# A change to a kernel

A Trainium2 kernel in raw Bass. Each change is traced through the code before it is run; then its result is given, and at the end why.

## The inputs

From the reference program:

~~~python
D_MODEL = 1024
BATCH = 1
SEQ = 256
DEPTH = 2
N_META = 16
EPS = 1e-6
SSD_D_INNER = 2 * D_MODEL
SSD_HEAD_DIM = 64
SSD_HEADS = SSD_D_INNER // SSD_HEAD_DIM
SSD_GROUPS = 8
SSD_HPG = SSD_HEADS // SSD_GROUPS
SSD_STATE = 128
SSD_CONV = 4
SSD_CHUNK = 128
SSD_CONV_DIM = SSD_D_INNER + 2 * SSD_GROUPS * SSD_STATE
SSD_IN_DIM = SSD_D_INNER + SSD_CONV_DIM + SSD_HEADS
MLA_HEADS = 16
MLA_NOPE = 64
MLA_ROPE = 32
MLA_V = 64
MLA_QK = MLA_NOPE + MLA_ROPE
MLA_Q_RANK = 384
MLA_KV_RANK = 256
MLA_IN_DIM = MLA_Q_RANK + MLA_KV_RANK + MLA_ROPE
ROPE_THETA = 10000.0
ATTN_BLOCK = 128
D_FF = 4 * D_MODEL
N_SSD_LAYERS = (DEPTH + 1) // 2
N_MLA_LAYERS = DEPTH // 2
N_MEM = 256
RMS_EPS = 1e-6
N_SUBNORMS = 6
ML_HEADS = 4
ML_QK_DIM = D_MODEL // 2 // ML_HEADS
ML_V_DIM = D_MODEL // ML_HEADS
ML_CHUNK = 64
ML_GATE_CAP = 15.0
ML_IN_WIDTH = 2 * ML_HEADS * ML_QK_DIM + 2 * D_MODEL + 2 * ML_HEADS
SB_HEADS = 16
SB_HEAD_DIM = D_MODEL // SB_HEADS
SB_BLOCK = 128
XA_HEADS = 4
def setup_inputs(seed=0):
    out = dict(first_inputs(seed))
    for name, value in second_inputs(seed + 1).items():
        if name != "x":
            out[name + "_2"] = value
    return out
def setup_inputs(seed=0):
    import zlib
    import numpy as np
    out = dict(_drawn_inputs(seed))
    spreads = {}
    factors = {'ssd_norm': 2.672,
     'mla_q_a_norm': 8.0,
     'mla_kv_a_norm': 8.0,
     'mla_q_norm': 8.0,
     'mla_k_norm': 8.0,
     'mem_norm_gain_2': 28.159,
     'ml_head_gain_2': 51.136,
     'norm_gains_2': 4.818}
    for name, (base, spread) in spreads.items():
        noise = np.random.default_rng([zlib.crc32(name.encode()), seed]).standard_normal(out[name].shape)
        drawn = base * np.exp(spread * noise) if base else spread * noise
        out[name] = __import__('jax').numpy.asarray(drawn.astype(out[name].dtype))
    for name, factor in factors.items():
        out[name] = (out[name] * factor).astype(out[name].dtype)
    return out
~~~

## The kernel

This version passes the check below. Parts that the changes do not touch are left out, as marked.

~~~python
from contextlib import ExitStack
import concourse.bass as bass
from concourse import mybir
ALU = mybir.AluOpType
ACT = mybir.ActivationFunctionType
AX = mybir.AxisListType
F32 = mybir.dt.float32
F32R = mybir.dt.float32r
T1 = 272
T2 = 256
NMETA = 16
TILES = [(0, 16), (16, 128), (144, 128)]
QUART = [(0, 6), (6, 6), (12, 5), (17, 5)]
COLS = {}
_at = 0
for _n, _w in [("eps", 1), ("one", 1), ("lnmix", 16), ("ones", 128), ("ident", 128), ("tri", 128), ("convw", 128),
               ("convb", 32), ("dtb", 1), ("alog", 1), ("ssdd", 16), ("ssdn", 16), ("lnmlp", 16),
               ("ntge", 128), ("nones", 128),
               ("m384", 384), ("s384", 384), ("n384", 384), ("msk2", 272), ("sel", 31),
               ("cos", 272), ("sin", 272), ("onerow", 256),
               ("qan", 3), ("kvan", 2), ("qn", 1), ("kn", 1), ("memn", 8), ("ng", 96), ("gatb", 1),
               ("hg", 8)]:
    COLS[_n] = (_at, _w)
    _at += _w
NCOL = _at
NFIRST = COLS["ntge"][0]
WSHAPE = {
# ... lines 28 to 35 left out
NRAW = 4
NWS = 4
LEAD = 3
LEAD_LO = 2
class Program:
    def __init__(self, sem):
        self.sem = sem
        self.queues = {e: [] for e in ("pe", "act", "dve", "pool", "sp")}
        self.seen = {e: {} for e in self.queues}
        self.stage("init")
    def stage(self, name):
        self.cur = {e: [self.sem(f"{e}_{name}"), 0] for e in ("pe", "act", "dve", "pool")}
# ... lines 48 to 62 left out
def waiting(s, n):
    return lambda eng: eng.wait_ge(s, n)
def counting(fn, s):
    return lambda eng: fn(eng).then_inc(s, 1)
def flat(ws):
    for w in ws:
        if w is None:
            continue
        if isinstance(w, list):
            yield from flat(w)
        else:
            yield w
class Slot:
    def __init__(self, ap):
        self.ap = ap
        self.free = []
        self.tok = None
class Ring:
    def __init__(self, aps):
        self.slots = [Slot(a) for a in aps]
        self.n = 0
    def next(self):
        s = self.slots[self.n % len(self.slots)]
        self.n += 1
        return s
def build_program(nc, cpack, xin, memin, W, out, plan, record):
    with ExitStack() as ctx:
        tag = "plan_" if plan is None else ""
        def sb(name, shape, dt=F32):
            return ctx.enter_context(nc.sbuf_tensor(tag + name, shape, dt))
        def sem(name):
            return ctx.enter_context(nc.semaphore(tag + name))
        P = Program(sem)
        cp = sb("cp", [128, NCOL])
        def cc(name, i=0, w=None, p0=0, p1=128):
            a, full = COLS[name]
            return cp[p0:p1, a + i:a + i + (full - i if w is None else w)]
        X = sb("X", [128, 8, T1])
        HNH = sb("HNH", [128, 8, T1], F32R)
        HNL = sb("HNL", [128, 8, T1], F32R)
        ASH = sb("ASH", [128, 16, T1], F32R)
        ASL = sb("ASL", [128, 16, T1], F32R)
        RAW = sb("RAW", [128, NRAW, 1024])
        WH = sb("WH", [128, NWS, 1024], F32R)
        WL = sb("WL", [128, NWS, 1024], F32R)
        SCR = sb("SCR", [128, 16128])
        Rbuf = sb("Rbuf", [128, 8, T1])
        SQ = sb("SQ", [128, 4, T1])
        TMP = sb("TMP", [128, 8, T1])
        banks = [ctx.enter_context(nc.psum_tensor(f"{tag}pb{i}", [128, 512], F32)) for i in range(8)]
        dring = Ring(banks[0:3])
        aring = Ring(banks[3:7])
        nring = Ring(banks[7:8])
# ... lines 116 to 121 left out
        def mm(o, l, r, start, stop, waits=(), inc=True, skip=False):
            return P.do("pe", lambda e: e.matmul(o, l, r, start=start, stop=stop, skip_group_check=skip), waits, inc)
        def tp(o, i, waits=(), inc=True):
            n = i.shape[0]
            idn = cc("ident", 0, n, 0, n)
            return P.do("pe", lambda e: e.transpose(o, i, idn), waits, inc)
        def act(o, i, f, waits=(), scale=1.0, bias=0.0, accum=None):
            if f == ACT.Tanh:
                tables("exp_and_others")
            if accum is None:
                return P.do("act", lambda e: e.activation(o, i, f, bias=bias, scale=scale), waits)
            return P.do("act", lambda e: e.activation(o, i, f, bias=bias, scale=scale, accum_out=accum), waits)
        def tt(eng, o, a, b, op, waits=()):
            return P.do(eng, lambda e: e.tensor_tensor(o, a, b, op), waits)
        def ts(eng, o, a, s1, op0, s2=None, op1=None, waits=()):
            if op1 is None:
                return P.do(eng, lambda e: e.tensor_scalar(o, a, s1, None, op0), waits)
            return P.do(eng, lambda e: e.tensor_scalar(o, a, s1, s2, op0, op1), waits)
        def stt(eng, o, a, s, b, op0, op1, waits=()):
            return P.do(eng, lambda e: e.scalar_tensor_tensor(out=o, in0=a, scalar=s, in1=b, op0=op0, op1=op1), waits)
        def copy(eng, o, a, waits=()):
            if eng == "act":
                return act(o, a, ACT.Copy, waits)
            return P.do(eng, lambda e: e.tensor_copy(o, a), waits)
        def recip(o, a, waits=()):
            return P.do("dve", lambda e: e.reciprocal(o, a), waits)
        def red(o, a, op, negate, waits=()):
            return P.do("dve", lambda e: e.tensor_reduce(o, a, AX.X, op, negate=negate), waits)
        def mset(eng, o, v, waits=()):
            return P.do(eng, lambda e: e.memset(o, v), waits)
        def bc(ap, n):
            return ap.unsqueeze(1).broadcast_to([ap.shape[0], n, ap.shape[1]])
        def bl(ap, n):
            return ap.unsqueeze(2).broadcast_to([ap.shape[0], ap.shape[1], n])
# ... lines 156 to 159 left out
        def dma(o, i, s, waits=()):
            P.do("sp", lambda e: e.dma_start(o, i).then_inc(s, 16), waits, inc=False)
# ... lines 162 to 166 left out
        def tables(name):
            if aset[0] != name:
                aset[0] = name
                P.queues["act"].append(lambda e: e.preload_act_table_set(name))
        LOGS = "natural_log_exp_and_others"
# ... lines 172 to 175 left out
        def load(i):
            name, r, m = plan[i]
            kc = WSHAPE[name][2]
            w = [split_tok[i - NRAW]] if i >= NRAW else []
            dma(RAW[:, i % NRAW, 0:kc * 128], W[name][r, m], s_raw[i % NRAW], w)
        def high_part(i):
            n = WSHAPE[plan[i][0]][2] * 128
            raw = RAW[:, i % NRAW, 0:n]
            wh = WH[:, i % NWS, 0:n]
            t = act(wh, raw, ACT.Copy, [(s_raw[i % NRAW], 16 * (i // NRAW + 1)),
                                        used_tok[i - NWS] if i >= NWS else None])
            hi_tok[i] = t
        def low_part(i):
            n = WSHAPE[plan[i][0]][2] * 128
            raw = RAW[:, i % NRAW, 0:n]
            wh = WH[:, i % NWS, 0:n]
            wl = WL[:, i % NWS, 0:n]
            split_tok[i] = tt("dve", wl, raw, wh.bitcast(F32), ALU.subtract, [hi_tok[i]])
        def piece(name, r, m):
# ... lines 195 to 201 left out
            if i == 1:
                dma(cp[:, NFIRST:], cpack[:, NFIRST:], s_in[1])
            while st["hi"] < min(i + LEAD + 1, len(plan)) or st["lo"] < min(i + LEAD_LO + 1, len(plan)):
                while st["load"] < len(plan) and (st["load"] < NRAW or st["load"] - NRAW in split_tok):
                    load(st["load"])
                    st["load"] += 1
                if st["hi"] < min(i + LEAD + 1, len(plan)) and st["hi"] < st["load"]:
                    high_part(st["hi"])
                    st["hi"] += 1
# ... lines 211 to 213 left out
            return i
        def block(name, m, xs, T, rows=(0,)):
            b = dring.next()
            o = b.ap[:, 0:T]
            n = 0
            for r in rows:
                i = piece(name, r, m)
                kc = WSHAPE[name][2]
                for k in range(kc):
                    xh, xl, tx = xs[n]
                    w = [b.free if n == 0 else None, split_tok[i] if k == 0 else None, tx]
                    s = i % NWS
                    wh = WH[:, s, k * 128:(k + 1) * 128]
                    wl = WL[:, s, k * 128:(k + 1) * 128]
                    n += 1
                    mm(o, wh, xh, n == 1, False, w, inc=False)
                    mm(o, wh, xl, False, False, inc=False)
                    t = mm(o, wl, xh, False, n == len(xs), inc=(k == kc - 1))
                used_tok[i] = t
            b.tok = t
            return b
        def split_x(src, g, h, l, waits, lo_eng="dve"):
            if g is None:
                t = act(h, src, ACT.Copy, waits)
                return tt(lo_eng, l, src, h.bitcast(F32), ALU.subtract, [t] + list(waits))
            t = act(h, src, ACT.Copy, waits, scale=g)
            return stt(lo_eng, l, src, g, h.bitcast(F32), ALU.mult, ALU.subtract, [t] + list(waits))
        class Sums:
            def __init__(self, T, ahead=True):
                if ahead:
                    tables(LOGS)
                self.T, self.b, self.n, self.pend, self.tok = T, nring.next(), 0, [], None
            def feed(self, a, tok):
                q = SQring.next()
                p = a.shape[0]
                t = act(q.ap[0:p, 0:self.T], a, ACT.Square, [tok, q.free])
                self.pend.append((q, p, t))
                if len(self.pend) > 2:
                    self.product(False)
            def product(self, last):
                q, p, t = self.pend.pop(0)
                self.tok = mm(self.b.ap[:, 0:self.T], cc("ones", 0, 128, 0, p), q.ap[0:p, 0:self.T],
                              self.n == 0, last, [t, self.b.free if self.n == 0 else None])
                q.free = [self.tok]
                self.n += 1
            def table(self, D, ring=Rring):
                while self.pend:
                    self.product(len(self.pend) == 1)
                r = ring.next()
                ra = r.ap[:, 0:self.T]
                tables(LOGS)
                t = act(ra, self.b.ap[:, 0:self.T], ACT.Ln, [self.tok, r.free, t_cp], scale=1.0 / D, bias=cc("eps"))
                r.tok = act(ra, ra, ACT.Exp, [t], scale=-0.5)
                self.r, self.D = r, D
            def refined(self):
                r = self.r
                r.tok = newton(r.ap[:, 0:self.T], self.b.ap[:, 0:self.T], self.D, r.tok)
                self.b.free = [r.tok]
                return r
            def end(self, D, ring=Rring):
                self.table(D, ring)
                return self.refined()
        def inv_rms(chunks, D, T, ring=Rring):
            sums = Sums(T)
            for a, tok in chunks:
                sums.feed(a, tok)
            return sums.end(D, ring)
        def newton(r, ss, D, t, dst=None):
            w = tring.next()
            wa = w.ap[0:r.shape[0], 0:r.shape[1]]
            t = stt("dve", wa, ss, 1e-6 * D, r, ALU.add, ALU.mult, [t, w.free])
            t = stt("dve", wa, wa, -0.5 / D, r, ALU.mult, ALU.mult, [t])
            t = stt("dve", r if dst is None else dst, wa, 1.5, r, ALU.add, ALU.mult, [t])
            w.free = [t]
            return t
        xt = [(s_x[c // 2], 16) for c in range(8)]
        hn = {"free": []}
        class NormIn:
            def __init__(self, gname, gi, t0, T):
                self.g, self.t0, self.T, self.xs, self.owed, self.sums = (gname, gi), t0, T, [], None, Sums(T)
            def feed(self, c):
                gname, gi = self.g
                x = X[:, c, self.t0:self.t0 + self.T]
                h, l = HNH[:, c, 0:self.T], HNL[:, c, 0:self.T]
                g = cc(gname, gi * 8 + c, 1)
                w = [xt[c], t_cp, hn["free"]]
                t = act(h, x, ACT.Copy, w, scale=g)
                self.sums.feed(x, xt[c])
                self.low()
                self.owed = (x, g, h, l, t, w)
            def low(self):
                if self.owed:
                    x, g, h, l, t, w = self.owed
                    self.owed = None
                    t = stt("dve", l, x, g, h.bitcast(F32), ALU.mult, ALU.subtract, [t] + w)
                    self.xs.append((h, l, t))
            def start(self, name, m):
                self.low()
                self.first = ((name, m), block(name, m, self.xs, self.T))
                return self.xs, self.sums.end(1024, Lring)
            def block(self, name, m):
                if self.first and self.first[0] == (name, m):
                    b = self.first[1]
                    self.first = None
                    return b
                return block(name, m, self.xs, self.T)
        def half_tanh(u, T, tok):
            e = tring.next()
            return e, act(e.ap[:, 0:T], u, ACT.Tanh, [tok, e.free])
        def run(coros, of=None):
            for c in list(coros):
                if next(c, "end") == "end":
                    (coros if of is None else of).remove(c)
        def finish(coros):
            while coros:
                run(coros)
        scr_free = [[]]
        P.stage("ssd")
        at = [0]
        def carve(*shape):
            n = 1
            for s in shape:
                n *= s
            a = SCR[:, at[0]:at[0] + n]
            at[0] += n
            assert at[0] <= 16128, at[0]
            if len(shape) == 2:
                return a.rearrange("p (a b) -> p a b", b=shape[1])
            if len(shape) == 3:
                return a.rearrange("p (a b c) -> p a b c", b=shape[1], c=shape[2])
            return a
        U = carve(2, T1 + 3)
        G6 = carve(3, 6, T1)
        YB = carve(2, 2, T1)
        dtT = carve(6, T1)
        dtk = carve(3, 32)
        adk = carve(3, 32)
        acs = carve(3, 32)
        dte = carve(2, 32)
        dec = carve(32)
        aex = carve(1)
        cbm = carve(2, 128)
        xdt = carve(2, 256)
        xdd = carve(2, 256)
        btk = carve(2, 128)
        EE = carve(2, 512)
        CE = carve(512)
        STA = carve(2, 256)
        ni = NormIn("lnmix", 0, 0, T1)
        for c in range(8):
            ni.feed(c)
        xs, R = ni.start("dt", 0)
        Rt = R.ap[:, 0:T1]
        t_pad = mset("pool", U[:, :, 0:3], 0.0)
        t_pad = ts("pool", cc("convw"), cc("convw"), 0.5, ALU.mult, waits=[t_cp])
        t_pad = ts("pool", cc("convb"), cc("convb"), 0.5, ALU.mult)
        b = ni.block("dt", 0)
        u = dtT[0:32, 0, :]
        t = tt("dve", u, b.ap[0:32, 0:T1], Rt[0:32, :], ALU.mult, [b.tok, R.tok])
        b.free = [t]
        t = ts("dve", u, u, cc("dtb", 0, 1, 0, 32), ALU.add, waits=[t, t_cp])
        t = act(dtT[0:32, 1, :], u, ACT.Abs, [t])
        t = act(dtT[0:32, 1, :], dtT[0:32, 1, :], ACT.Exp, [t], scale=-1.0)
        t1 = act(dtT[0:32, 2, :], dtT[0:32, 1, :], ACT.Ln, [t], bias=cc("one", 0, 1, 0, 32))
        t2 = ts("dve", dtT[0:32, 3, :], dtT[0:32, 1, :], 1.0, ALU.add, waits=[t])
        t3 = stt("dve", dtT[0:32, 4, :], dtT[0:32, 3, :], -1.0, dtT[0:32, 1, :], ALU.add, ALU.subtract, [t2, t1])
        t4 = recip(dtT[0:32, 3, :], dtT[0:32, 3, :], [t3])
        t5 = tt("dve", dtT[0:32, 4, :], dtT[0:32, 4, :], dtT[0:32, 3, :], ALU.mult, [t4])
        t6 = stt("dve", dtT[0:32, 2, :], u, 0.0, dtT[0:32, 2, :], ALU.max, ALU.add, [t1, t5])
        t_dt = tt("dve", dtT[0:32, 0, :], dtT[0:32, 2, :], dtT[0:32, 4, :], ALU.subtract, [t6])
        t_ae = act(aex[0:32, :], cc("alog", 0, 1, 0, 32), ACT.Exp, [t_cp])
        t_adt = ts("dve", dtT[0:32, 5, :], dtT[0:32, 0, :], aex[0:32, 0:1], ALU.mult, -1.0, ALU.mult,
                   [t_dt, t_ae])
        def dt_core():
            b = aring.next()
            for i, (o, L) in enumerate(TILES):
                tp(b.ap[0:L, 64 * i:64 * i + 32], dtT[0:32, 0, o:o + L], [t_adt, b.free], inc=False)
# ... lines 391 to 395 left out
            yield
            b = aring.next()
            for i, (o, L) in enumerate(TILES):
                mm(b.ap[0:L, 64 * i:64 * i + 32], cc("tri", 0, L, 0, L), adk[0:L, i, :], True, True,
# ... lines 400 to 417 left out
        def silu_to(dst, u, T, tok, w):
            e, t = half_tanh(u, T, tok)
            t = stt("dve", dst, e.ap[:, 0:T], 1.0, u, ALU.add, ALU.mult, [t, w])
            e.free = [t]
            return t
        late = []
        def conv_block(ch, b, dst, w):
            j = nU[0] % 2
            nU[0] += 1
            t = tt("dve", U[:, j, 3:3 + T1], b.ap[:, 0:T1], Rt, ALU.mult, [b.tok, R.tok, ufree[j], t_pad])
            b.free = [t]
            v = tring.next()
            va = v.ap[:, 0:T1]
            t = act(va, U[:, j, 3:3 + T1], ACT.Identity, [t, v.free], scale=cc("convw", 96 + ch, 1),
                    bias=cc("convb", ch, 1))
            return v, t, (ch, j)
        def taps(v, t, cu):
            if cu:
                ch, j = cu
                va = v.ap[:, 0:T1]
                for k in range(3):
                    t = stt("dve", va, U[:, j, k:k + T1], cc("convw", 32 * k + ch, 1), va, ALU.mult, ALU.add, [t])
                ufree[j] = [t]
            return t
# ... lines 442 to 488 left out
            def weigh(i):
                o, L = TILES[i]
                q = (3 * g + i) % 2
                E4 = EE[:, q, :].rearrange("p (h l) -> p h l", h=4)
                tm = tt("dve", E4[0:L, :, 0:L], E4[0:L, :, 0:L], bc(cbm[0:L, q, 0:L], 4), ALU.mult,
                        [prep[i][0], prep[i][4]])
                s_free["cbm"][q] = [tm]
                prep[i][0] = tm
# ... lines 497 to 587 left out
        def silu_end(v, e, te, dst, w, gtok, j):
            gtok[j] = stt("dve", dst, e.ap[:, 0:T1], 1.0, v.ap[:, 0:T1], ALU.add, ALU.mult, [te, w])
            e.free = v.free = [gtok[j]]
        coros = [dt_core()]
        fresh = []
        def ripen(keep=1):
            if late:
                silu_end(*late.pop())
            if len(fresh) > keep:
                v, t, cu, dst, w, gt_, j = fresh.pop(0)
                t = taps(v, t, cu)
                e, te = half_tanh(v.ap[:, 0:T1], T1, t)
                late.append((v, e, te, dst, w, gt_, j))
        for g in range(8):
            s = g % 2
            u = g % 3
            G = G6[:, u]
# ... lines 605 to 623 left out
        R.free = [gtok[5]]
        def down_to_x(name, xs, T, t0, rows=(0,), scale=None, ni=None, between=None):
            for m in range(8):
                if between:
# ... lines 628 to 648 left out
        ni = NormIn("lnmlp", 0, 0, T1)
        t = down_to_x("ssdo", ax, T1, 0, rows=(1,), ni=ni)
        for c in range(16):
            as_free[c] = [t]
        def mlp(layer, ni, nxt):
            P.stage(f"mlp{layer}")
            xs, R = ni.start(f"up{layer}", 0)
            up_ni = ni
            R2 = Lring.next()
            R2.tok = tt("dve", R2.ap[:, 0:T1], R.ap[:, 0:T1], R.ap[:, 0:T1], ALU.mult, [R.tok, R2.free])
            R.free = [R2.tok]
            toks = [None] * 16
            def up(q):
                for j in range(8):
                    b = up_ni.block(f"up{layer}", 8 * q + j)
                    c = (q % 2) * 8 + j
                    v = tring.next()
                    va = v.ap[:, 0:T1]
                    t = act(va, b.ap[:, 0:T1], ACT.Relu, [b.tok, v.free])
                    b.free = [t]
                    t = tt("pool", va, va, va, ALU.mult, [t])
                    toks[c] = split_x(va, None, ASH[:, c, 0:T1], ASL[:, c, 0:T1], [t, as_free[c]])
                    v.free = [toks[c]]
                hn["free"] = [b.tok]
            def down(q, ni=None):
                ax = [(ASH[:, c, 0:T1], ASL[:, c, 0:T1], toks[c]) for c in range((q % 2) * 8, (q % 2) * 8 + 8)]
                t = down_to_x(f"down{layer}", ax, T1, 0, rows=(q,), scale=R2, ni=ni)
                for c in range((q % 2) * 8, (q % 2) * 8 + 8):
                    as_free[c] = [t]
            up(0)
            up(1)
            down(0)
            up(2)
            down(1)
            up(3)
            down(2)
            ni = NormIn(*nxt)
            down(3, ni)
            return ni
        for e in ("pe", "act", "dve", "pool"):
            P.queues[e].append(waiting(s_in[1], 16))
        ni = mlp(0, ni, ("lnmix", 1, 0, T1))
# ... lines 691 to 701 left out
        xs, R = ni.start("mlain", 0)
# ... lines 703 to 714 left out
        R.free = [t]
# ... lines 716 to 721 left out
        def column_sums(b, c, q, p, first, last, waits, inc):
            for i, o in enumerate((0, 16, 144)):
                t = mm(b.ap[:, c + i:c + i + 1], q[0:p, o:o + 128], cc("ones", 0, 1, 0, p), first, last,
                       waits, inc=inc and i == 2)
            return t
        RC = carve(16)
# ... lines 728 to 741 left out
        b.free = [t]
# ... lines 743 to 749 left out
        v.free = [t_kpr]
# ... lines 751 to 753 left out
        def v_core(c, s, tv):
            b = aring.next()
            for i, (o, L) in enumerate(TILES):
                t = tp(b.ap[0:L, 128 * i:128 * i + 128], vT[:, s, o:o + L], [tv, b.free], inc=(i == 2))
            vfree[s] = [t]
            for i, (o, L) in enumerate(TILES):
                t2 = copy("dve", vtk[0:L, i, 128 * c:128 * c + 128], b.ap[0:L, 128 * i:128 * i + 128], [t])
            b.free = [t2]
            vtok.append(t2)
            yield
        ksum = {}
        def k_core(h, t_n):
            q = SQring.next()
            t = act(q.ap[0:64, 0:T1], Kt[0:64, h, :], ACT.Square, [t_n, q.free])
            yield
            if h == 0:
                ksum["b"] = nring.next()
                mm(ksum["b"].ap[0:16, 0:T1], cc("ones", 0, 16, 64, 96), kpr[64:96, 1, :], True, False,
                   [t_ksq, ksum["b"].free], inc=False)
            t = mm(ksum["b"].ap[0:16, 0:T1], cc("sel", 15 - h, 16, 0, 64), q.ap[0:64, 0:T1], False, h == 15, [t])
            q.free = [t]
            ksum["t"] = t
# ... lines 776 to 791 left out
        Rkv.free = [tn]
        finish(coros)
        RK = carve(T1)
# ... lines 795 to 798 left out
        b.free = [t_rk]
        SC = 96 ** -0.5
# ... lines 801 to 803 left out
        PB = TMP
        obank = {}
        SS = carve(2, 432)
        PT = carve(2, 656)
        MX = carve(2, 12)
        sfree = [[], []]
        pfree = [[], []]
        RH = carve(3, 16)
        t_mx = mset("pool", MX[:, :, 4:5], 1.0, done)
        def q_core(h, s, bq, tq):
            u = h % 3
            Q = Qt[:, u, :]
            v = tring.next()
            t = stt("dve", Q[0:96, :], bq.ap[0:96, 0:T1], cc("qn", 0, 1, 0, 96), cc("cos", 0, T1, 0, 96), ALU.mult,
                    ALU.mult, [tq, qfree[u]])
            t2 = stt("dve", v.ap[64:96, 0:T1], bq.ap[96:128, 0:T1], cc("qn", 0, 1, 96, 128),
                     cc("sin", 0, T1, 96, 128), ALU.mult, ALU.mult, [v.free])
            q = SQring.next()
            tsq = act(q.ap[0:96, 0:T1], bq.ap[0:96, 0:T1], ACT.Square, [t2, q.free])
            bq.free = [tsq]
            tn = tt("dve", Q[64:96, :], Q[64:96, :], v.ap[64:96, 0:T1], ALU.add, [t, t2])
            v.free = [tn]
            bk = aring.next()
            t = mm(bk.ap[0:96, 0:T1], cc("ident", h, 1, 0, 16).broadcast_to([16, 96]), RK[0:16, :], True, True,
                   [t_rk, bk.free])
            t1 = stt("dve", Kt[0:64, h, :], Kt[0:64, h, :], cc("kn", 0, 1, 0, 64), bk.ap[0:64, 0:T1], ALU.mult,
                     ALU.mult, [t])
            t2 = tt("dve", Kt[64:96, h, :], kpr[64:96, 0, :], bk.ap[64:96, 0:T1], ALU.mult, [t_kpr])
            bk.free = [t2]
            ktok[h] = [t1, t2]
            yield
            b = aring.next()
            t = column_sums(b, 0, q.ap, 96, True, True, [tsq, b.free], True)
            q.free = [t]
            r = RH[:, u, :]
            t = tt("dve", r[:, 0:3], b.ap[:, 0:3], RC[:, 3:6], ALU.mult, [t, t_rc])
            b.free = [t]
            t = act(r[:, 3:6], r[:, 0:3], ACT.Ln, [t], scale=1.0 / 96, bias=cc("eps"))
            t = act(r[:, 3:6], r[:, 3:6], ACT.Exp, [t], scale=-0.5)
            yield
            t = newton(r[:, 3:6], r[:, 0:3], 96, t)
            t_rh = stt("dve", r[:, 6:9], r[:, 3:6], SC, RC[:, 0:3], ALU.mult, ALU.mult, [t])
            K = Kt[:, h, :]
            ba = aring.next()
            mm(ba.ap[0:16, 0:16], Q[0:96, 0:16], K[0:96, 0:16], True, True, [tn, ktok[h], ba.free], inc=False)
            ta = mm(ba.ap[:, 16:160], Q[0:96, 16:144], K[0:96, 0:144], True, True)
            bb = aring.next()
            tb = mm(bb.ap[:, 0:272], Q[0:96, 144:272], K[0:96, 0:272], True, True, [bb.free])
            qfree[u] = [tb]
            S = SS[:, s, :]
            M = MX[:, s, :]
# ... lines 855 to 857 left out
            tr = []
            for n, Lq, c0, w, bk, k0, msk in segs:
                t = stt("dve", S[0:Lq, c0:c0 + w], bk.ap[0:Lq, k0:k0 + w], RH[0:Lq, u, 6 + n:7 + n], msk, ALU.mult,
                        ALU.add, [ta, tb, sfree[s], t_rh])
                bk.free = [t]
                t = red(M[0:Lq, n:n + 1], S[0:Lq, c0:c0 + w], ALU.max, True, [t])
                tr.append(t)
            te = []
            for n, Lq, c0, w, bk, k0, msk in segs:
                te.append(act(S[0:Lq, c0:c0 + w], S[0:Lq, c0:c0 + w], ACT.Exp, [tr[n], t_mx], bias=M[0:Lq, n:n + 1],
                              accum=M[0:Lq, 4 + n:5 + n]))
            yield
            tr = recip(M[:, 8:11], M[:, 4:7], [te, t_mx])
            for n, Lq, c0, w, bk, k0, msk in segs:
                t = act(S[0:Lq, c0:c0 + w], S[0:Lq, c0:c0 + w], ACT.Copy, [tr], scale=M[0:Lq, 8 + n:9 + n])
            yield
            b0 = aring.next()
            tp(b0.ap[0:16, 0:16], S[0:16, 0:16], [t, b0.free], inc=False)
            tp(b0.ap[0:16, 16:144], S[:, 16:32], inc=False)
            t0 = tp(b0.ap[0:16, 144:272], S[:, 160:176])
            b1 = aring.next()
            tp(b1.ap[:, 0:128], S[:, 32:160], [b1.free], inc=False)
            tp(b1.ap[:, 128:256], S[:, 176:304], inc=False)
            t1 = tp(b1.ap[:, 256:384], S[:, 304:432])
            sfree[s] = [t1]
            T_ = PT[:, s, :]
# ... lines 884 to 895 left out
            mm(o[:, 0:272], vtk[0:16, 0, vc:vc + 64], T_[0:16, 0:272], True, False,
               [t2, t3, vtok[-1], ob.free if e == 0 else None], inc=False, skip=True)
            mm(o[:, 16:272], vtk[:, 1, vc:vc + 64], T_[:, 272:528], False, False, inc=False, skip=True)
            t = mm(o[:, 144:272], vtk[:, 2, vc:vc + 64], T_[:, 528:656], False, True, skip=True)
# ... lines 900 to 905 left out
        def step(h):
            if 0 <= h < 16:
                next(heads[h], None)
# ... lines 909 to 921 left out
        ox = [(ASH[:, 8 + c, 0:T1], ASL[:, 8 + c, 0:T1], otok[c]) for c in range(8)]
        ni = NormIn("lnmlp", 1, 0, T1)
        t = down_to_x("mlao", ox, T1, 0, ni=ni)
        for c in range(8, 16):
            as_free[c] = [t]
        at[0] = 0
        Y = carve(8, T2)
        MR = carve(8, T2)
        MX2 = sb("MX2", [128, 16])
        RM = sb("RM", [128, T2])
        KM = carve(8, T2)
        VM = SCR[:, at[0]:at[0] + 2048].rearrange("p (i d) -> p i d", i=2)
        at[0] += 2048
        base = at[0]
        dma(MR, memin, s_in[2], [xt])
        t_mem = (s_in[2], 16)
        yf = {"free": list(xt)}
        kvf = {"free": list(xt)}
        ni = mlp(1, ni, ("ng", 0, NMETA, T2))
        def post(name, ax, gi, nxt, filler=()):
            toks = []
            sums = Sums(T2)
            for m in range(8):
                b = block(name, m, ax, T2)
                t = copy("dve", Y[:, m, :], b.ap[:, 0:T2], [b.tok, yf["free"]])
                b.free = [t]
                toks.append(t)
                sums.feed(Y[:, m, :], t)
            return b.tok, post_norm(toks, sums, gi, nxt, filler)
        def post_norm(toks, sums, gi, nxt, filler=()):
            filler = list(filler)
            for f in filler[:2]:
                f()
            r = sums.end(1024)
            ni = NormIn(*nxt) if nxt else None
            ft = []
            def add(m, t):
                d = X[:, m, NMETA:T1]
                xt[m] = tt("pool" if m % 2 else "dve", d, d, Y[:, m, :], ALU.add, [t, xt[m]])
                ft.append(xt[m])
                if ni:
                    ni.feed(m)
            for m in range(8):
                if m + 2 < len(filler):
                    filler[m + 2]()
                t = stt("dve", Y[:, m, :], Y[:, m, :], cc("ng", gi * 8 + m, 1), r.ap[:, 0:T2], ALU.mult, ALU.mult,
                        [r.tok, toks[m], t_cp])
                if m:
                    add(m - 1, tprev)
                tprev = t
            add(7, t)
            for f in filler[10:]:
                f()
            r.free = [t]
            yf["free"] = ft
            return ni
        def transposed(src, tsrc, dst, wfree, eng="dve"):
            b = aring.next()
            tp(b.ap[:, 0:128], src[:, 0:128], [tsrc, b.free], inc=False)
            t = tp(b.ap[:, 128:256], src[:, 128:256])
            t2 = copy(eng, dst, b.ap[:, 0:256].rearrange("p (i d) -> p i d", i=2), [t, wfree])
            b.free = [t2]
            return t, t2
# ... lines 985 to 988 left out
        def mem_split():
            mx.clear()
            for c in range(8):
                if c:
                    yield
                tok = split_x(MR[:, c, :], cc("memn", c, 1), ASH[:, 8 + c, 0:T2], ASL[:, 8 + c, 0:T2],
                              [t_mem, as_free[8 + c]])
                mx.append((ASH[:, 8 + c, 0:T2], ASL[:, 8 + c, 0:T2], tok))
        def k_block(layer, m):
            def f():
                b = block(f"xkv{layer}", m, mx, T2)
                ktk[m] = tt("dve", KM[:, m, :], b.ap[:, 0:T2], RM[:, :], ALU.mult, [b.tok, t_rm, kvf["free"]])
                b.free = [ktk[m]]
                for c in range(8, 16):
                    as_free[c] = [b.tok]
            return f
        def v_end():
            v, c = vpend.pop()
            t, t2 = transposed(v.ap[:, 0:T2], v.tok, VM[:, :, 128 * c:128 * c + 128], kvf["free"])
            v.free = [t]
            vtk4[c] = t2
        def v_block(layer, c):
            def f():
                b = block(f"xkv{layer}", 8 + c, mx, T2)
                v = tring.next()
                v.tok = tt("dve", v.ap[:, 0:T2], b.ap[:, 0:T2], RM[:, :], ALU.mult, [b.tok, v.free, t_rm])
                b.free = [v.tok]
                if vpend:
                    v_end()
                vpend.append((v, c))
                for k in range(8, 16):
                    as_free[k] = [b.tok]
            return f
        def cross(layer, ni, filler, nxt):
# ... lines 1023 to 1029 left out
            QX = carve(2, 2, T2)
            S = carve(2, 2, T2)
            PT = carve(2, 2, T2)
# ... lines 1033 to 1036 left out
            def core(h, s, tq):
# ... lines 1038 to 1044 left out
                M = MX2[:, 8 * s:8 * s + 8]
# ... lines 1046 to 1088 left out
            ax = [(ASH[:, c, 0:T2], ASL[:, c, 0:T2], otok[c]) for c in range(8)]
            t, ni = post(f"xo{layer}", ax, layer * 6 + 3, nxt, filler)
            for c in range(8):
                as_free[c] = [t]
            return ni
        def ffn(layer, ni, nxt):
            P.stage(f"ffn{layer}")
            xs, R = ni.start(f"gu{layer}", 0)
            toks = [None] * 16
            yt = [None] * 8
            def up(q):
                c0, n = QUART[q]
                for j in range(n):
                    bg = ni.block(f"gu{layer}", 2 * (c0 + j))
                    v = tring.next()
                    va = v.ap[:, 0:T2]
                    t = stt("dve", va, bg.ap[:, 0:T2], 0.5, R.ap[:, 0:T2], ALU.mult, ALU.mult,
                            [bg.tok, R.tok, v.free])
                    bg.free = [t]
                    e, te = half_tanh(va, T2, t)
                    t = stt("dve", va, e.ap[:, 0:T2], 1.0, va, ALU.add, ALU.mult, [te])
                    e.free = [t]
                    bu = block(f"gu{layer}", 2 * (c0 + j) + 1, xs, T2)
                    t = tt("dve", va, va, bu.ap[:, 0:T2], ALU.mult, [t, bu.tok])
                    bu.free = [t]
                    c = (q % 2) * 8 + j
                    toks[c] = split_x(va, None, ASH[:, c, 0:T2], ASL[:, c, 0:T2], [t, as_free[c]])
                    v.free = [toks[c]]
                hn["free"] = [bu.tok]
            def down(q, sums=None):
                c0, n = QUART[q]
                a0 = (q % 2) * 8
                ax = [(ASH[:, c, 0:T2], ASL[:, c, 0:T2], toks[c]) for c in range(a0, a0 + n)]
                for m in range(8):
                    b = block(f"fd{layer}_{n}", m, ax, T2, rows=(q % 2,))
                    if q == 0:
                        yt[m] = tt("dve", Y[:, m, :], b.ap[:, 0:T2], R.ap[:, 0:T2], ALU.mult,
                                   [b.tok, yf["free"]])
                        b.free = [yt[m]]
                    else:
                        v = tring.next()
                        t = tt("dve", v.ap[:, 0:T2], b.ap[:, 0:T2], R.ap[:, 0:T2], ALU.mult, [b.tok, v.free])
                        b.free = [t]
                        R.free = [t]
                        yt[m] = tt("pool", Y[:, m, :], Y[:, m, :], v.ap[:, 0:T2], ALU.add, [t, yt[m]])
                        v.free = [yt[m]]
                    if sums:
                        sums.feed(Y[:, m, :], yt[m])
                for c in range(a0, a0 + 8):
                    as_free[c] = [b.tok]
            up(0)
            up(1)
            down(0)
            up(2)
            down(1)
            up(3)
            down(2)
            sums = Sums(T2)
            down(3, sums)
            return post_norm(yt, sums, layer * 6 + 5, nxt)
        P.stage("mlstm")
        at[0] = base
        gt = carve(6, T2)
        KQ = carve(2, 2, T2)
        vT2 = carve(2, T2)
        vtk2 = carve(2, 2, 256)
        wk = carve(2, 4)
        E3 = carve(2, 384)
        EBm = carve(2, T2)
        SO = carve(2, 2, T2)
        HH = carve(2, 2, T2)
        xs, R = ni.start("gate", 0)
        Rt = R.ap[:, 0:T2]
        b = ni.block("gate", 0)
        g = [gt[:, i, :] for i in range(6)]
        t = tt("dve", g[0][0:64, :], b.ap[0:64, 0:T2], Rt[0:64, :], ALU.mult, [b.tok, R.tok])
        b.free = [t]
        t_gate = t
        wkd = {}
        def gate_core():
            t = ts("dve", g[0][0:64, :], g[0][0:64, :], cc("gatb", 0, 1, 0, 64), ALU.add, waits=[t_gate])
            t = act(g[0][0:64, :], g[0][0:64, :], ACT.Tanh, [t], scale=1.0 / 15)
            yield
            t = ts("dve", g[0][0:64, :], g[0][0:64, :], 15.0, ALU.mult, waits=[t])
            t = copy("dve", g[1][0:4, :], g[0][32:36, :], [t])
            t1 = act(g[2][0:4, :], g[1][0:4, :], ACT.Abs, [t])
            t1 = act(g[2][0:4, :], g[2][0:4, :], ACT.Exp, [t1], scale=-1.0)
            t1 = act(g[2][0:4, :], g[2][0:4, :], ACT.Ln, [t1], bias=cc("one", 0, 1, 0, 4))
            yield
            t1 = stt("dve", g[1][0:4, :], g[1][0:4, :], 0.0, g[2][0:4, :], ALU.min, ALU.subtract, [t1])
            one_r = cc("onerow", 0, 256, 0, 4)
            t1 = P.do("dve", lambda e: e.tensor_tensor_scan(g[3][0:4, :], one_r, g[1][0:4, :], 0.0, ALU.mult, ALU.add), [t1])
            t_w = tt("dve", g[2][0:4, :], g[0][0:4, :], g[3][0:4, :], ALU.subtract, [t1])
            t_m = P.do("dve", lambda e: e.tensor_tensor_scan(g[4][0:4, :], one_r, g[2][0:4, :], 0.0, ALU.mult, ALU.max), [t_w])
            t_bm = tt("dve", g[5][0:4, :], g[3][0:4, :], g[4][0:4, :], ALU.add, [t_m])
            wkd.update(m=t_m, bm=t_bm)
            yield
            b = aring.next()
            tp(b.ap[:, 0:4], g[2][0:4, 0:128], [t_w, b.free], inc=False)
            t = tp(b.ap[:, 4:8], g[2][0:4, 128:256])
            wkd["t"] = copy("dve", wk[:, :, :], b.ap[:, 0:8].rearrange("p (i h) -> p i h", i=2), [t])
            b.free = [wkd["t"]]
            yield
# ... lines 1192 to 1199 left out
        def ml_core(h, s, tkq, tvs, tso):
            bb = aring.next()
            mm(bb.ap[:, 0:256], cc("ident", h, 1, 0, 4).broadcast_to([4, 128]), g[4][0:4, :], True, True, [wkd["m"], bb.free],
               inc=False)
            t = mm(bb.ap[:, 256:512], cc("ident", h, 1, 0, 4).broadcast_to([4, 128]), g[5][0:4, :], True, True, [wkd["bm"]])
            E = E3[:, s, :]
# ... lines 1206 to 1211 left out
            bb.free = [teb, td]
            bs = aring.next()
            k = KQ[:, s, 0, :]
            q = KQ[:, s, 1, :]
# ... lines 1216 to 1221 left out
            yield
            bn = aring.next()
            for c in range(2):
                mm(bn.ap[:, 256 * c:256 * c + 256], vtk2[:, s, 0, 128 * c:128 * c + 128], E[:, 0:256], True, False,
# ... lines 1226 to 1228 left out
            vkf[s] = [t]
            bd = aring.next()
            mm(bd.ap[:, 0:256], cc("ones"), E[:, 0:256], True, False, [bd.free], inc=False, skip=True)
            t2 = mm(bd.ap[:, 128:256], cc("ones"), E[:, 256:384], False, True, skip=True)
            e3f[s] = [t2]
            B = EBm[:, s, :]
# ... lines 1235 to 1240 left out
            H = HH[:, s]
# ... lines 1242 to 1245 left out
            yield
            sums = Sums(T2, False)
            for c in range(2):
                sums.feed(H[:, c, :], t4)
            yield
            sums.table(256)
            yield
            r = sums.refined()
            for c in range(2):
                t5 = stt("dve", H[:, c, :], H[:, c, :], cc("hg", 2 * h + c, 1), r.ap[:, 0:T2], ALU.mult, ALU.mult,
                         [r.tok])
            r.free = [t5]
            t5 = tt("pool", H, H, SO[:, s], ALU.mult, [t5, tso])
            sof[s] = [t5]
            t6 = split_x(H, None, ASH[:, 2 * h:2 * h + 2, 0:T2], ASL[:, 2 * h:2 * h + 2, 0:T2],
                         [t5, as_free[2 * h], as_free[2 * h + 1]])
            hhf[s] = [t6]
            mtok[2 * h] = mtok[2 * h + 1] = t6
        coros = [gate_core()]
        ms = mem_split()
        msum = Sums(T2, False)
        for h in range(4):
            s = h % 2
            tvs = []
            pend = None
            for j in range(6):
                b = block("mlin", 6 * h + j, xs, T2)
                if j < 2:
                    t = tt("dve", KQ[:, s, j, :], b.ap[:, 0:T2], Rt, ALU.mult, [b.tok, R.tok, kqf[s]])
                    tkq = t
                elif j < 4:
                    t = tt("dve", vT2[:, j - 2, :], b.ap[:, 0:T2], Rt, ALU.mult, [b.tok, v2f[j - 2]])
                    pend = (j - 2, t)
                else:
                    v = tring.next()
                    t = stt("dve", v.ap[:, 0:T2], b.ap[:, 0:T2], 0.5, Rt, ALU.mult, ALU.mult, [b.tok, v.free])
                    e, te = half_tanh(v.ap[:, 0:T2], T2, t)
                    tso = ts("dve", SO[:, s, j - 4, :], e.ap[:, 0:T2], 0.5, ALU.mult, 0.5, ALU.add, [te, sof[s]])
                    e.free = [tso]
                    v.free = [te]
                b.free = [t]
                run(coros)
                if j in (3, 4):
                    jj, tv = (0, tv0) if j == 3 else (1, tv1)
                    ta, tb = transposed(vT2[:, jj, :], tv, vtk2[:, s, :, 128 * jj:128 * jj + 128], vkf[s])
                    v2f[jj] = [ta]
# ... lines 1292 to 1297 left out
                if h == 0:
                    msum.feed(MR[:, j, :], t_mem)
                    if j == 5:
                        for c in (6, 7):
                            msum.feed(MR[:, c, :], t_mem)
                if h > 1:
                    next(ms, None)
            R.free = [t]
            finish(coros)
            if h == 0:
                Rm = msum.end(1024)
                t_rm = copy("dve", RM[:, :], Rm.ap[:, 0:T2], [Rm.tok])
                Rm.free = [t_rm]
            coros = [ml_core(h, s, tkq, tvs, tso)]
        fill = [k_block(0, m) for m in range(8)] + [v_block(0, m) for m in range(8)]
        while coros:
            fill.pop(0)()
            run(coros)
        ax = [(ASH[:, c, 0:T2], ASL[:, c, 0:T2], mtok[c]) for c in range(8)]
        t, ni = post("mlo", ax, 1, ("ng", 2, NMETA, T2), fill)
        for c in range(8):
            as_free[c] = [t]
        ni = cross(0, ni, [k_block(1, m) for m in range(8)], ("ng", 4, NMETA, T2))
        ni = ffn(0, ni, ("ng", 6, NMETA, T2))
# ... lines 1322 to 1324 left out
        QK = carve(2, 2, T2)
# ... lines 1326 to 1329 left out
        xs, R = ni.start("sbqkv", 0)
# ... lines 1331 to 1337 left out
        def sb_core(c, s, tqk, tv):
# ... lines 1339 to 1351 left out
            for e in range(2):
                z, t = zs[e]
                L = Ls[:, s, e, :]
# ... lines 1355 to 1363 left out
            for e in range(2):
                z, t = zs[e]
                L = Ls[:, s, e, :]
# ... lines 1367 to 1405 left out
        R.free = [t]
# ... lines 1407 to 1411 left out
        t, ni = post("sbo", ax, 7, ("ng", 8, NMETA, T2), fill)
        for c in range(8):
            as_free[c] = [t]
        ni = cross(1, ni, (), ("ng", 10, NMETA, T2))
# ... lines 1416 to 1424 left out
        def _(e):
            for f in P.queues["sp"]:
                f(e)
        @block_.tensor
        def _(e):
            for f in P.queues["pe"]:
                f(e)
        @block_.scalar
        def _(e):
            for f in P.queues["act"]:
                f(e)
        @block_.vector
        def _(e):
            for f in P.queues["dve"]:
                f(e)
        @block_.gpsimd
        def _(e):
            for f in P.queues["pool"]:
                f(e)
def make_plan(nc, ap_cpack, ap_x, ap_mem, W, out):
    record = []
    build_program(nc, ap_cpack, ap_x, ap_mem, W, out, None, record)
    return record
def kernel(**inputs):
# ... lines 1449 to 1452 left out
    def lay(w, r, kc):
        m = w.shape[1] // 128
        return np.ascontiguousarray(
            w.reshape(r, kc, 128, m, 128).transpose(0, 3, 2, 1, 4)).reshape(r, m, 128, kc * 128)
    def padded(w, m, at=0):
        o = np.zeros((w.shape[0], m), np.float32)
        o[:, at:at + w.shape[1]] = w
        return o
# ... lines 1461 to 1506 left out
    C = np.zeros((128, NCOL), np.float32)
    def put(name, a, i=0, p0=0):
        c = COLS[name][0] + i
        C[p0:p0 + a.shape[0], c:c + a.shape[1]] = a
    def colm(v):
        return v.reshape(-1, 128).T
# ... lines 1513 to 1561 left out
    def feat(a):
        return np.ascontiguousarray(a.T.reshape(8, 128, a.shape[0]).transpose(1, 0, 2))
# ... lines 1564 to 1569 left out
    ap = {n: nc.dram_tensor(n, list(a.shape), mybir.dt.float32, kind="ExternalInput").ap() for n, a in arrays.items()}
    out = nc.dram_tensor("out_0", [128, 8, T2], mybir.dt.float32, kind="ExternalOutput").ap()
    W = {n: ap["in_w_" + n] for n in arr}
# ... lines 1573 to 1578 left out
~~~

## The check

Each version is built for the chip and then run in the instruction-level simulator with its race detector on. The run must end, and the outputs must be finite and agree with the reference within bounds. A version can fail by a data race, a semaphore race, a deadlock, NaN or inf, wrong values, a read of memory that it has not written, or a refusal by the build. The simulator fills memory that was never written with NaN and refuses most reads of bytes that still belong to an earlier tile.

## Change 1, to the kernel above

~~~diff
--- before.py
+++ after.py
@@ -239,17 +239,29 @@
             t = act(h, src, ACT.Copy, waits, scale=g)
             return stt(lo_eng, l, src, g, h.bitcast(F32), ALU.mult, ALU.subtract, [t] + list(waits))
         class Sums:
-            def __init__(self, T, ahead=True):
+            def __init__(self, T, ahead=True, pairs=0):
                 if ahead:
                     tables(LOGS)
+                self.pairs, self.half = pairs, None
                 self.T, self.b, self.n, self.pend, self.tok = T, nring.next(), 0, [], None
             def feed(self, a, tok):
+                while len(self.pend) > (1 if self.pairs else 2):
+                    self.product(False)
                 q = SQring.next()
                 p = a.shape[0]
-                t = act(q.ap[0:p, 0:self.T], a, ACT.Square, [tok, q.free])
-                self.pend.append((q, p, t))
-                if len(self.pend) > 2:
-                    self.product(False)
+                o = q.ap[0:p, 0:self.T]
+                t = act(o, a, ACT.Square, [tok, q.free])
+                if self.half:
+                    q0, o0, t0 = self.half
+                    self.half = None
+                    self.pairs -= 1
+                    t = tt("pool", o0, o0, o, ALU.add, [t0, t])
+                    q.free = [t]
+                    self.pend.append((q0, p, t))
+                elif self.pairs:
+                    self.half = (q, o, t)
+                else:
+                    self.pend.append((q, p, t))
             def product(self, last):
                 q, p, t = self.pend.pop(0)
                 self.tok = mm(self.b.ap[:, 0:self.T], cc("ones", 0, 128, 0, p), q.ap[0:p, 0:self.T],
@@ -290,7 +302,7 @@
         hn = {"free": []}
         class NormIn:
             def __init__(self, gname, gi, t0, T):
-                self.g, self.t0, self.T, self.xs, self.owed, self.sums = (gname, gi), t0, T, [], None, Sums(T)
+                self.g, self.t0, self.T, self.xs, self.owed, self.sums = (gname, gi), t0, T, [], None, Sums(T, pairs=3)
             def feed(self, c):
                 gname, gi = self.g
                 x = X[:, c, self.t0:self.t0 + self.T]
@@ -823,7 +835,7 @@
             bq.free = [tsq]
             tn = tt("dve", Q[64:96, :], Q[64:96, :], v.ap[64:96, 0:T1], ALU.add, [t, t2])
             v.free = [tn]
-            bk = aring.next()
+            bk = nring.next()
             t = mm(bk.ap[0:96, 0:T1], cc("ident", h, 1, 0, 16).broadcast_to([16, 96]), RK[0:16, :], True, True,
                    [t_rk, bk.free])
             t1 = stt("dve", Kt[0:64, h, :], Kt[0:64, h, :], cc("kn", 0, 1, 0, 64), bk.ap[0:64, 0:T1], ALU.mult,
@@ -940,7 +952,7 @@
         ni = mlp(1, ni, ("ng", 0, NMETA, T2))
         def post(name, ax, gi, nxt, filler=()):
             toks = []
-            sums = Sums(T2)
+            sums = Sums(T2, pairs=3)
             for m in range(8):
                 b = block(name, m, ax, T2)
                 t = copy("dve", Y[:, m, :], b.ap[:, 0:T2], [b.tok, yf["free"]])
@@ -1143,7 +1155,7 @@
             down(1)
             up(3)
             down(2)
-            sums = Sums(T2)
+            sums = Sums(T2, pairs=3)
             down(3, sums)
             return post_norm(yt, sums, layer * 6 + 5, nxt)
         P.stage("mlstm")
@@ -1263,7 +1275,7 @@
             mtok[2 * h] = mtok[2 * h + 1] = t6
         coros = [gate_core()]
         ms = mem_split()
-        msum = Sums(T2, False)
+        msum = Sums(T2, False, pairs=3)
         for h in range(4):
             s = h % 2
             tvs = []
~~~

### Trace

1. The hunks, in order.
- `Sums.__init__`: new `pairs`, `half`.
- `Sums.feed`: products are drained before `SQring.next()`. Paired squares are added on "pool" into the first slot `q0`, and the second slot gets `q.free = [t]`. Touches `SQ` [128, 4, T1], taken as four slots (the ring's construction is left out), and `nring` (bank 7).
- `NormIn`: `pairs=3`.
- `q_core`: `bk` moves from `aring` (banks 3 to 6) to `nring` (bank 7).
- `post`, `ffn`, `msum`: `pairs=3`.

2. One `Sums` with `pairs=3`, eight feeds, slots A, B, C, D.
- f0: A, half.
- f1: B, add A+=B, pairs=2, pend=[A].
- f2: length 1 is not above 1; C, half.
- f3: D, add C+=D, pairs=1, pend=[A,C].
- f4: 2>1, `product(A)` sets `A.free`; then A is taken, half; pend=[C].
- f5: B, whose free is the add of f1; add A+=B, pairs=0, pend=[C,A].
- f6: the limit is now 2 and 2>2 is false, so no product. `SQring.next()` returns C, which is still in pend.

Question: is C overwritten before its product? At f5 the limit was 1 and pend=[C] had length 1, so nothing drained. At f6 `self.pairs` is 0, `len(self.pend) > 2` is false, and nothing drains. Slot count: f0 A, f1 B, f2 C, f3 D, f4 A, f5 B, f6 C, f7 D. With four slots, f6 lands on C while pend=[C,A].

3. The ring size decides whether step 2 holds. `SQ = sb("SQ", [128, 4, T1])` gives four rows of T1, and `feed` writes `q.ap[0:p, 0:self.T]` with T up to T1=272. At most four slots of that width fit in `SQ`. The line that builds `SQring` is left out (lines 116 to 121). The printed shape supports four. The old code held at most three pending slots plus the one being taken, which fits four as well.

4. The pend lengths, checked again line by line. At f3, `self.half` is (C) and `self.pend.append((q0, p, t))` appends C, giving [A,C]. At f4 `self.pairs` is 1, so the limit is 1, and `while len(self.pend) > 1` pops A only, giving [C]. `elif self.pairs:` stores half=A. At f5 `self.pairs` is still 1 at the loop head and the length is 1: no pop. The add follows, `self.pairs -= 1` gives 0, and pend=[C,A]. At f6 the limit is 2: no pop. Step 2 stands.

5. What orders f6's write to C. The line is `t = act(o, a, ACT.Square, [tok, q.free])`. `C.free` was last set by an earlier user of the ring, or is `[]` in the first `NormIn`. In the pair branch only the second slot gets `q.free = [t]`; `q0.free` is set in `product`, which has not yet been called for C. So the Square of chunk 6 waits on `xt[6]` and a stale token. After f6, pend=[C(t of add f3), A, C(t of square 6)]. At f7, 3>2, and `product` emits the matmul reading C with waits `[t, ...]`, where `t` is the pool add of f3.

6. The conflicting accesses to C in the first `NormIn("lnmix", 0, 0, T1)`:
- pool: `tt("pool", o0, o0, o, ALU.add, [t0, t])` of f3 reads and writes C.
- act: Square of chunk 6 writes C.
- pe: the product emitted at f7 reads C, waiting on the pool add only.

Does a chain order the act write after the pool add of f3? The act instructions between f3 and f6 (f5's copy waits like f4's):
- f4's copy waits `[xt[c], t_cp, hn["free"]]`, with `hn["free"]` empty.
- f4's Square waits on `A.free`, the product of A, which waited on the pool add of f1.
- f5's Square waits on `B.free`, the add of f1.
- f6's copy waits on DMA tokens.

None of these names the add of f3; only f7's Square does, through `D.free`, and it comes later. So the act write and the pool read-write of C are unordered. The pe read at f7 and the act write of f6 have no token in either direction as well. The Trainium skill, page "Trainium Architecture — The Big Picture", states that the engines run independently and synchronise only through semaphores, so this is a race on SBUF.

7. The values, should the detector be set aside. If square 6 lands before the add of f3, C ends as sq6+sq3 and both reads of C see it. If it lands after the add and before the pe read, chunks 2 and 3 are lost and chunk 6 counts twice. Only when the pe read happens to fall between the add and square 6 is the sum right. The missing order is present on every schedule, and it is met before any output is compared.

8. The end of the sequence. f7 pops C and takes D, whose free is the add of f3; pend=[A,C,D]. `table` drains three products with `last` on the final one. The total is 1+1+3 = 5 matmuls, `start` on `self.n == 0` only, into one bank with 272 columns. No wait names a token that is produced later, so no cycle forms here.

9. Legality of the new add. Its operands are fp32 SBUF slices on partitions 0 to 127, with no PSUM operand, which GpSimd can take. Both inputs are waited through `[t0, t]`. Each Q7 core touches only its own partitions. Its pool neighbours (`t_pad` memset and scalings, adds into `X` and `Y`) touch other buffers.

10. Other call sites. `post`, `ffn`'s `down(3, sums)` and every later `NormIn` feed eight chunks and repeat the f6 collision. `msum` feeds j=0..5 then 6, 7 during h=0, when `coros` holds only `gate_core`, which takes no SQ slot: the same pattern again. `ml_core`'s `Sums(T2, False)` keeps `pairs=0` with two feeds, pend at most 2, safe. With `pairs=0` the pend reaches 3 and is cut to 2 before the next slot is taken, which four slots cover.

11. `bk = nring.next()` in `q_core`. The matmul waits `[t_rk, bk.free]`. `b.free = [t_rk]` is printed after the RK step, and `bk.free = [t2]` is set before the first `yield`, so the next head's matmul waits on the last DVE reader of bank 7. The output is [96, 272] fp32, within one bank. The shifted `aring` rotation depends on how `step` interleaves heads, and those lines are left out. All of this runs long after the first `NormIn`.

12. Weighing. The first fault met is in the first `NormIn`, at chunk 6: ScalarE rewrites slot C while its pair sum is still pending, unordered against the pool add and the TensorE read. It rests on a ring of four slots, which the shape of `SQ` supports. Wrong sums would follow, but the race detector should stop the run first. The forecast is a data race.

Verdict before the run: it fails with a data race (chance of passing: 4 in 100).

### Result

The version failed with a data race.

~~~text
RaceCondition: Single-core race (core 0)
WRITE(SQ) without proper synchronization with prior op WRITE(SQ) which is Pool instruction #7, but this WRITE is only synchronized with Pool instructions through #6.
Prior Instruction I-22934 :  PL TensorTensor wait:S[act_ssd]>=8 out=[dt.float32@SQ_set+544:[[1088, 128], [1, 272]]] in=[dt.float32@SQ_set+544:[[1088, 128], [1, 272]], dt.float32@SQ_set+816:[[1088, 128], [1, 272]]] op=AluOpType.add  update:S[pool_ssd]++1
Current Instruction I-15009 : ACT Activation out=[dt.float32@SQ_set+544:[[1088, 128], [1, 272]]] in=[dt.float32@X_set+1632:[[2176, 128], [1, 272]], 0, 1, 0] func=ActivationFunctionType.Square  update:S[act_ssd]++1
~~~

## Trying a fix

Steps 2, 5 and 6 found this fault. Pool instruction #7 is the f3 add into the third slot of SQ (offset 544 = 2*272); the Square, likely f6's, is ordered only through #6, f1's add. The repair must drain that slot's product before reuse.

~~~diff
--- before.py
+++ after.py
@@ -246,5 +246,5 @@
                 self.T, self.b, self.n, self.pend, self.tok = T, nring.next(), 0, [], None
             def feed(self, a, tok):
-                while len(self.pend) > (1 if self.pairs else 2):
+                while len(self.pend) > 1:
                     self.product(False)
                 q = SQring.next()
~~~

At f6 pend=[C,A] now drains C, so its Square waits on the TensorE product, which waited on the add of f3; f7 drains A and takes D. Eight feeds still give five products, and unpaired sums again hold at most two pending slots. The remaining risk is `bk` in bank 7: if the left-out line that picks `obank` takes `nring` too, a held output would be overwritten. Chance of passing: 70 in 100.

The patched version passed the check.

The run confirms that a limit of 1 closes the reported race, and `bk = nring.next()` passed with it; the patched version was not run on a chip. The forecast's `obank` risk was a guess at left-out lines, and it did not show. The patch cures the fault and keeps the pairs. It gives up some slack: f7 emits A's product early.

## Why change 1 failed

The deciding rule comes from the code: a slot in `pend` may be retaken only after `product` has set its `q.free`. Before the change `feed` cut `pend` back to two after each append, so a slot's product was emitted before the ring returned to it. A chip could be harmed too: the Trainium skill, "Trainium Architecture — The Big Picture", says engines synchronise only through semaphores, so the sum of squares could be corrupted (not run).

The trace in hindsight. One sentence of step 3 is false: the old code held at most two pending slots when it took a new one, not three, because `feed` cut `pend` back to two after each append. The forecast did not depend on it. Steps 2 and 4 decided the case by running `pend` to feed 6, and step 6 named the pair of accesses. Step 3 rested on the left-out construction of `SQring`; the message bears out four slots, with row length 1088 = 4×272 and chunk 6 landing at offset 544. Step 11 left the `aring` rotation to left-out lines; the patched version keeps `bk = nring.next()` and passed, so the check found nothing there. The unordered TensorE read of step 6 and the repeats of step 10 share the cause and were not reached by the failing run; the patched version, which keeps the pairs at all those sites, passed.

To carry over. When a change alters how long a ring slot stays pending, run the feeds by hand past the wrap of the ring and check that each slot's `free` token is set before `next()` returns it again. Check in particular the trip at which a drain limit depends on a counter that the same loop decrements.
